# A change to a kernel

A Trainium2 kernel in Tile. Each change is traced through the code before it is run; then its result is given, and at the end why.

## The inputs

From the reference program:

~~~python
D_MODEL = 2048
BATCH = 1
SEQ = 256
DEPTH = 2
GRID_W = 64
CTX_LEN = 256
N_MIXERS = 2
N_RET_LAYERS = (DEPTH + 1) // 2
N_ATTN_LAYERS = DEPTH // 2
RET_HEADS = 8
RET_DK = D_MODEL // RET_HEADS
RET_DV = 2 * RET_DK
RET_CHUNK = 128
RET_QK_W = RET_HEADS * RET_DK
RET_V_W = RET_HEADS * RET_DV
RET_IN = 2 * RET_QK_W + 2 * RET_V_W
ATTN_HEADS = 16
ATTN_KV_HEADS = 4
ATTN_HEAD_DIM = D_MODEL // ATTN_HEADS
ATTN_GROUP = ATTN_HEADS // ATTN_KV_HEADS
WINDOW = 128
ATTN_BLOCK = 128
ATTN_Q_W = ATTN_HEADS * ATTN_HEAD_DIM
ATTN_KV_W = ATTN_KV_HEADS * ATTN_HEAD_DIM
ATTN_IN = 2 * ATTN_Q_W + 2 * ATTN_KV_W
ROPE_BASE = 10000.0
EPS = 1e-6
NEG_INF = -1e30
DEPTH_2 = 1
MEM_LEN = 256
HEAD_DIM = 128
MOBA_HEADS = 8
MOBA_BLOCK = 256
MOBA_TOPK = 3
MOBA_Q_CHUNK = 16
DIL_CONFIGS = ((128, 1), (512, 4), (2048, 16))
DIL_HEADS_PER_GROUP = 4
MEM_HEADS = 4
MEM_HEAD_DIM = 256
ROPE_THETA = 10000.0
RMS_EPS = 1e-6
NEG = -1e30
N_BRANCH = 3
W_A = MOBA_HEADS * HEAD_DIM
def setup_inputs(seed=0):
    out = dict(first_inputs(seed))
    for name, value in second_inputs(seed + 1).items():
        if name != "x":
            out[name + "_2"] = value
    return out
def setup_inputs(seed=0):
    import zlib
    import numpy as np
    out = dict(_drawn_inputs(seed))
    spreads = {}
    factors = {'ada_b': 5.337,
     'ret_norm_gain': 2.804,
     'attn_q_gain': 8.0,
     'attn_k_gain': 8.0,
     'attn_sink': 8.0,
     'norm_in_g_2': 6.421,
     'norm_mem_g_2': 8.0}
    for name, (base, spread) in spreads.items():
        noise = np.random.default_rng([zlib.crc32(name.encode()), seed]).standard_normal(out[name].shape)
        drawn = base * np.exp(spread * noise) if base else spread * noise
        out[name] = __import__('jax').numpy.asarray(drawn.astype(out[name].dtype))
    for name, factor in factors.items():
        out[name] = (out[name] * factor).astype(out[name].dtype)
    return out
~~~

## The kernel

This version passes the check below. Parts that the changes do not touch are left out, as marked.

~~~python
from collections import deque
from contextlib import ExitStack
import numpy as np
import concourse.bass as bass
import concourse.tile as tile
from concourse import mybir
from concourse._compat import with_exitstack
F16 = mybir.dt.float16
F32 = mybir.dt.float32
F32R = mybir.dt.float32r
AF = mybir.ActivationFunctionType
ALU = mybir.AluOpType
AX = mybir.AxisListType
P = 128
D = 2048
NT = 256
# ... lines 17 to 19 left out
C_ID = 0
C_RROPE = 128
C_AROPE = C_RROPE + 1024
C_SROPE = C_AROPE + 512
C_MWIN = C_SROPE + 512
# ... lines 25 to 30 left out
def _constants():
# ... lines 32 to 57 left out
    def mask(ok):
        return np.where(ok, f(0), f(NEG)).astype(f).reshape(P, -1)
    cst[:, C_MWIN : C_MWIN + 512] = mask(np.abs(d) <= 128)
    cst[:, C_MCAUS : C_MCAUS + 512] = mask(d >= 0)
    for g, (w, r) in enumerate(((128, 1), (512, 4), (2048, 16))):
        o = C_MDIL + g * 512
        cst[:, o : o + 512] = mask((d >= 0) & (d <= w) & (d % r == 0))
# ... lines 65 to 67 left out
    iot = np.stack([np.maximum(r, 0), np.maximum(-r, 0), 128 + u - p, 384 - u + p], 1)
    return cst, iot.reshape(P, -1).astype(np.float16)
class Unit:
    def __init__(self, pieces):
        self.pieces = pieces
        self.raw = None
class Step:
# ... lines 75 to 80 stand in the diff
    nc = tc.nc
    V, S, PE, G, SY = nc.vector, nc.scalar, nc.tensor, nc.gpsimd, nc.sync
    cp = ctx.enter_context(tc.tile_pool(name="cp", bufs=1))
    rg = ctx.enter_context(tc.tile_pool(name="rg", bufs=1))
    tp = ctx.enter_context(tc.tile_pool(name="tp", bufs=1))
    wp = ctx.enter_context(tc.tile_pool(name="wp", bufs=3))
    ps_g = ctx.enter_context(tc.tile_pool(name="ps_g", bufs=8, space=bass.MemoryType.PSUM))
    dp = ctx.enter_context(tc.tile_pool(name="dp", bufs=1, space=bass.MemoryType.DRAM))
    ctx.enter_context(tc.manual_schedule())
    cnt = [0]
    def nm(s):
        cnt[0] += 1
        return f"{s}_{cnt[0]}"
    def reg(i, shape, dt=F32):
        return rg.tile([P] + list(shape), dt, tag=f"c{i}", name=nm(f"c{i}"))
    def et(shape=(512,), dt=F32):
        return tp.tile([P] + list(shape), dt, tag="e", name=nm("e"), bufs=4)
    def bt(shape=(512,), dt=F32):
        return tp.tile([P] + list(shape), dt, tag="b", name=nm("b"), bufs=5)
    def rrt(shape, dt=F32):
        return tp.tile([P] + list(shape), dt, tag="rr", name=nm("rr"))
    def iot_(shape, dt=F32):
        return tp.tile([P] + list(shape), dt, tag="io", name=nm("io"))
    def st(shape):
        return tp.tile([P] + list(shape), F32, tag="s", name=nm("s"), bufs=12)
    def pg(shape=(512,)):
        return ps_g.tile([P] + list(shape), F32, tag="g", name=nm("g"))
    def pa(shape=(512,)):
        return ps_g.tile([P] + list(shape), F32, tag="g", name=nm("a"))
    def const(shape, name, dt=F32):
        return cp.tile([P] + list(shape), dt, tag=name, name=name)
    def f32(ap):
        return ap.bitcast(F32)
    def split(src, H, L):
        S.copy(H, src)
        V.tensor_sub(L, src, f32(H))
    def mm3(ps, a, b, start, stop):
        PE.matmul(ps, a[0], b[0], start=start, stop=False)
        PE.matmul(ps, a[0], b[1], start=False, stop=False)
        PE.matmul(ps, a[1], b[0], start=False, stop=stop)
    bgq = deque()
    steps = []
    def pump(n):
        while n and bgq:
            try:
                next(bgq[0])
                n -= 1
            except StopIteration:
                bgq.popleft()
    def drain():
        while bgq:
            pump(1)
    flags = set()
    def drain_until(flag):
        while flag not in flags:
            pump(1)
    def ada_unit(W, r0, c0, fn):
        steps.append(Step(Unit([(0, 512, W[r0 : r0 + 512, c0 : c0 + 512])]), None, fn))
    def gemm(W, units, cols, mode, prov, done, nt=2, interleave=None, narrow=False):
        box = {}
        mine = []
        nm_ = 4 if mode == "B" else nt
        nk = 4 * len(units)
        pack = 2 if mode == "B" and narrow else 1
        def make(hs, u, half):
            def fn(wH, wL):
                if hs == 0:
                    box["ps"] = []
                for m in range(nm_):
                    if hs == 0:
                        if pack == 1:
                            box["ps"].append(pg())
                        elif m % 2 == 0:
                            bank = pg([2, NT])
                            box["ps"] += [bank[:, 0], bank[:, 1]]
                    ps = box["ps"][m]
                    head, tail = m % pack == 0, m % pack == pack - 1
                    for q in range(2):
                        kt = 4 * u + 2 * half + q
                        first = hs == 0 and q == 0
                        last = hs * 2 + q == nk - 1
                        if mode == "B":
                            w = (wH[:, q, m * P : m * P + P], wL[:, q, m * P : m * P + P])
                            pieces = prov(kt)
                            for H, L, o, n in pieces:
                                mm3(ps[:, o : o + n], w, (H, L), first and head and o == 0, last and tail and o == pieces[-1][2])
                        else:
                            mm3(ps, prov(kt, m), (wH[:, q], wL[:, q]), first, last)
                if hs * 2 + 2 == nk:
                    done(box["ps"])
            return fn
        hs = 0
        for u in units:
            un = Unit([(o, n, W[u * 512 : u * 512 + 512, c0 : c0 + n]) for o, (c0, n) in _offs(cols)])
            for half in range(2):
                s = Step(un, half, make(hs, u, half))
                steps.append(s)
                mine.append(s)
                hs += 1
            if interleave:
                interleave()
        return mine
    def _offs(cols):
        o, r = 0, []
        for c0, n in cols:
            r.append((o, (c0, n)))
# ... lines 187 to 202 stand in the diff
        rows(v2, 48 * l, A["ada_b"][l], 48)
    rows(v2, 96, A["attn_q_gain"][0], 1)
# ... lines 205 to 219 stand in the diff
    V.memset(one32, 1.0)
    ones = const([P], "ones", F32R)
    V.tensor_copy(ones, one32)
    one64 = et([64])
    V.memset(one64, 0.0)
    V.memset(one64[:, 32:33], 1.0)
    sel = const([64], "sel", F32R)
    V.tensor_copy(sel, one64)
    cT = const([KT, 32], "cT")
    V.memset(cT, 0.0)
    vec1 = const([96], "vec1")
    vec2 = const([98], "vec2")
    ngain = vec1[:, 0:32]
    memg = vec1[:, 32:48]
    ing = vec1[:, 48:64]
    retg = vec1[:, 64:96]
    adab = vec2[:, 0:96]
    qgain = vec2[:, 96:97]
    kgain = vec2[:, 97:98]
    tv = pa([P])
    PE.transpose(tv, v1, ident)
# ... lines 241 to 264 stand in the diff
        W = A["ada_w"][l]
        def unit(u):
            def fn(raw):
                if u == 0:
                    box["ps"] = pa()
                for j in range(4):
                    PE.matmul(
# ... lines 272 to 278 left out
                if u == 3:
                    bgq.appendleft(fin())
            return fn
        def fin():
            e = et()
            S.copy(e, box["ps"])
            yield
            yield
            t = pa([4, 4, 32])
            for f in range(4):
                PE.transpose(t[:, f], e[:, f * P : f * P + P], ident)
            m = st([4, 2])
            V.tensor_reduce(m, t[:, :, :, 0:2].rearrange("p f j i -> p f i j"), axis=AX.X, op=ALU.add)
            which, f0 = c // 4, (c % 4) * 4
            b0 = l * 48 + c * 4
            dst = mods[l][which][:, f0 : f0 + 4, :]
            bias = adab[:, b0 : b0 + 4].unsqueeze(2).to_broadcast([P, 4, 2])
            if which == 1:
                gb = ngain[:, l * 16 + f0 : l * 16 + f0 + 4].unsqueeze(2).to_broadcast([P, 4, 2])
                V.tensor_tensor(m, m, bias, op=ALU.add)
                V.scalar_tensor_tensor(dst, m, 1.0, gb, op0=ALU.add, op1=ALU.mult)
            else:
                V.tensor_tensor(dst, m, bias, op=ALU.add)
            if after:
                after()
        return [lambda u=u: ada_unit(W, u * 512, c * 512, unit(u)) for u in range(4)]
    mkD = dp.tile([8, P, NT], F32, name="mkD")
    mvD = dp.tile([2, P, 1024], F32, name="mvD")
    xD = dp.tile([4, P, 4, 512], F32, name="xD")
    yD = dp.tile([8, P, 4, 512], F32, name="yD")
# ... lines 309 to 359 stand in the diff
            for t in range(4):
                PE.transpose(ps[:, t * P : t * P + P], xn[t][:, f * P : f * P + P], ident)
            if f % 2:
                S.copy(xT[f // 4][:, f % 4], ps)
            else:
                V.tensor_copy(xT[f // 4][:, f % 4], ps)
            if f % 4 == 3:
                G.dma_start(xD[f // 4], xT[f // 4])
            yield
    xH, xL = [None] * 4, [None] * 4
    def gen_h(j):
        xH[j] = reg(j, [4, 512], F32R)
        xL[j] = reg(4 + j, [4, 512], F32R)
        sh, sc, _ = mods[0]
        for k in range(4):
            kt = 4 * j + k
            t = et()
            V.tensor_tensor(t, xT[j][:, k], rb0, op=ALU.mult)
            for i in range(2):
# ... lines 379 to 390 stand in the diff
            prov=lambda kt: [(mH[kt // 8][:, kt % 8], mL[kt // 8][:, kt % 8], 0, NT)], done=done, narrow=True,
        )
    def mem_v(c):
# ... lines 394 to 400 stand in the diff
            prov=lambda kt, m: (
                mH[kt // 8][:, kt % 8, m * P : m * P + P],
                mL[kt // 8][:, kt % 8, m * P : m * P + P],
            ),
            done=done,
        )
    rW = A["ret_w_in"][0]
    iot = iot_([4, 384], F16)
    G.dma_start(iot.rearrange("p a b -> p (a b)"), A["iota"])
    def load_rrope():
        R["rope"] = rrt([2, 2, NT])
        G.dma_start(R["rope"].rearrange("p a b c -> p (a b c)"), A["consts"][:, C_RROPE : C_RROPE + 1024])
    def xprov(kt):
        return [(xH[kt // 4][:, kt % 4], xL[kt // 4][:, kt % 4], 0, 512)]
    def xprovA(kt, m):
# ... lines 416 to 429 left out
                V.tensor_tensor(raw, ps[m][:, 0:NT], R["rope"][:, 0, m % 2], op=ALU.mult)
                V.tensor_tensor(sw, sw, R["rope"][:, 1, m % 2], op=ALU.mult)
# ... lines 432 to 452 left out
    def ret_S(h):
# ... lines 454 to 462 left out
        V.tensor_tensor(G1, G1, G2, op=ALU.add)
# ... lines 464 to 466 left out
        for t in range(2):
# ... lines 468 to 478 left out
            raw = bt()
            V.scalar_tensor_tensor(raw[:, 0:NT], ps[:, 0:NT], 0.0625, G1[:, u0 : u0 + NT], op0=ALU.mult, op1=ALU.mult)
            V.scalar_tensor_tensor(raw[:, NT:512], ps[:, NT:512], 0.0625, E[:, u0 : u0 + NT], op0=ALU.mult, op1=ALU.mult)
            split(raw, PH[:, t * 512 : t * 512 + 512], PL[:, t * 512 : t * 512 + 512])
            yield
        ps = pa([2, NT])
# ... lines 485 to 490 left out
                    d == 0,
                    d == 1,
                )
        raw = bt()
        for t in range(2):
            u0 = P - P * t
# ... lines 497 to 510 stand in the diff
    def ret_PV(h):
        vH, vL, PH, PL = R["vH"], R["vL"], R["PH"], R["PL"]
        o = R["o"] = reg(13, [4, 512])
        acc = None
        for j in range(4):
            ps = pa()
# ... lines 517 to 533 left out
            S.copy(o[:, j], ps)
            sq = bt()
            S.activation(sq, ps, AF.Square)
            if acc is None:
                acc = sq
            else:
                V.tensor_tensor(acc, acc, sq, op=ALU.add)
            yield
        R["r"] = yield from sum_bc(acc, 512, 512)
        yield
    def ret_Y(h):
# ... lines 545 to 547 left out
            V.tensor_tensor(o[:, j], o[:, j], sg[:, j], op=ALU.mult)
            if j % 2:
                yield
        G.dma_start(yD[h], o)
        yield
    def at(step, fn):
# ... lines 554 to 588 stand in the diff
            t = part[name] = reg(region, [4, 512])
            for m in range(4):
                S.copy(t[:, m], ps[m])
        return done
    def part_in(name, done):
        def f(ps):
            for m in range(4):
                V.tensor_tensor(ps[m], ps[m], part[name][:, m], op=ALU.add)
            done(ps)
        return f
    def qk_cols(h):
        return [(h * 256, 256), (2048 + h * 256, 256)]
    def v_cols(h):
# ... lines 602 to 619 stand in the diff
    for h in range(8):
        if h:
            gemm(rW, range(4), qk_cols(h), "B", xprov, ret_qk_done(h), interleave=sp)
            gemm(rW, range(4), v_cols(h), "A", xprovA, ret_v_done(h), nt=4, interleave=sp)
        gemm(rW, range(4), g_cols(h), "B", xprov, ret_g_done(h), interleave=sp)
    oW = A["ret_w_out"][0]
    yH, yL = [None] * 4, [None] * 4
    X1 = {}
    ystage = deque()
# ... lines 629 to 631 left out
    def y_load(kt):
        e = (rrt if (kt // 2) % 2 == 0 else iot_)([2, 512])
        G.dma_start(e, yD[kt // 4][:, kt % 4 : kt % 4 + 2])
        ystage.append(e)
    def y_split(kt):
# ... lines 637 to 640 left out
        split(ystage.popleft(), yH[h][:, j : j + 2], yL[h][:, j : j + 2])
    def y_prefetch(base, kt0):
        gem = [s for s in steps if s.half is not None]
        for i in range(8):
            kt = kt0 + 2 * i
            b = gem[gem.index(base) + i - 2]
            at(b, lambda kt=kt: y_split(kt))
            b = gem[gem.index(base) + i - 4]
            b.post.append(lambda kt=kt: y_load(kt))
    def x1_alloc():
        drain()
        X1["l"] = [reg(8, [8, NT]), reg(9, [8, NT])]
        X1["c"] = [reg(10, [8, NT]), reg(11, [8, NT])]
        for q in range(4):
            f0 = (q % 2) * 4
            G.dma_start(X1["l"][q // 2][:, f0 : f0 + 4], xD[q][:, :, 0:NT])
            G.dma_start(X1["c"][q // 2][:, f0 : f0 + 4], xD[q][:, :, NT:512])
# ... lines 658 to 679 stand in the diff
            if c == 0:
                y_prefetch(mine[0], 16 * half)
                if half == 0:
                    at(mine[6], x1_alloc)
    while adaq:
        adaq.popleft()()
# ... lines 686 to 713 stand in the diff
        ]
    def h1pl(kt):
        return h1p(kt)[:1]
    def h1pA(kt, m):
        k = "lc"[m // 2]
        s = slice((m % 2) * P, (m % 2) * P + P)
        return (h1["H"][k][kt // 8][:, kt % 8, s], h1["L"][k][kt // 8][:, kt % 8, s])
    T = {}
    def rope_sw(dst, src, w):
        for a in range(0, P, 2 * w):
# ... lines 724 to 746 stand in the diff
            V.tensor_tensor(e[:, 0], e[:, 0], T["rope"][:, 1], op=ALU.mult)
            V.tensor_tensor(k, k, T["rope"][:, 0], op=ALU.mult)
            V.tensor_tensor(k, k, e[:, 0], op=ALU.add)
            split(kr[:, m], kH[:, m], kL[:, m])
            yield
    def at_v_done(ps):
        T["vH"] = reg(14, [4, 512], F32R)
# ... lines 754 to 770 stand in the diff
            s = slice(2 * i, 2 * i + 2)
            split(qr[:, 1, s], sq[:, 0, s], sq[:, 1, s])
        yield
        yield
        ps = pa([NT])
        for h in range(4):
            for i in range(2):
                PE.matmul(ps[0:32], sel[:, 32 - h : 64 - h], sq[:, i, h], start=h + i == 0, stop=h + i == 4)
        e = et([NT])
        S.copy(e[0:32], ps[0:32])
        sw = [et([2, NT]), et([2, NT])]
        for i in range(2):
            s = slice(2 * i, 2 * i + 2)
            rope_sw(sw[i], qr[:, 0, s], 32)
        yield
        ps = pa([2, 32])
        for t in range(2):
            PE.transpose(ps[:, t], e[0:32, t * P : t * P + P], ident[0:32, 0:32])
        rq = st([2, 4])
        S.activation(rq, ps[:, :, 0:4], AF.Sqrt, scale=1.0 / P, bias=epsb)
        V.reciprocal(rq, rq)
        V.tensor_scalar(rq, rq, SCALE, None, op0=ALU.mult)
        yield
        qHL = reg(11, [2, 4, NT], F32R)
        for h in range(4):
            w = sw[h // 2][:, h % 2]
            q = qr[:, 0, h]
            G.tensor_tensor(w, w, T["rope"][:, 1], op=ALU.mult)
            G.tensor_tensor(q, q, T["rope"][:, 0], op=ALU.mult)
            G.tensor_tensor(q, q, w, op=ALU.add)
            if h % 2:
# ... lines 802 to 808 stand in the diff
            lambda h: [(T["kH"][:, g], T["kL"][:, g])],
            lambda h, t: (T["vH"][:, t, g * P : g * P + P], T["vL"][:, t, g * P : g * P + P]),
            512, 1,
            lambda h, i: rq[:, i, h : h + 1],
            T["mask"],
            lambda h: g * 4 + h,
            lambda h, j: T["go"][:, 1, h],
            9,
        )
    def attend(nh, qf, kf, vf, nk, nd, scale, mask, sink, of, ptreg):
# ... lines 819 to 825 left out
        def scores(h):
            mx = st([2])
            qs, ks = qf(h), kf(h)
            if nk == NT:
                sb, pb = bt([2, NT]), pa([2, NT])
# ... lines 831 to 833 left out
            for i in range(2):
# ... lines 835 to 837 left out
                if nk > NT:
                    sc = scale(h, i)
# ... lines 840 to 854 left out
        def softmax(h):
# ... lines 856 to 859 left out
            if sink is not None:
                es = st([2])
# ... lines 862 to 896 left out
    def at_g_done(g):
        def done(ps):
            for m in range(4):
                S.activation(T["go"][:, 0, m], ps[m][:, 0:NT], AF.Silu)
            bgq.append(at_y(g))
        return done
    def at_y(g):
        if g == 0:
            Y1["H"] = [reg(4, [8, NT], F32R), reg(5, [8, NT], F32R)]
            Y1["L"] = [reg(6, [8, NT], F32R), reg(7, [8, NT], F32R)]
        o = T["go"][:, 1]
        for i in range(2):
            s = slice(2 * i, 2 * i + 2)
            V.tensor_tensor(o[:, s], o[:, s], T["go"][:, 0, s], op=ALU.mult)
# ... lines 911 to 926 stand in the diff
    gt1 = mods[1][2]
    def out1_done(c):
        def done(ps):
            if c == 0:
                drain()
                X2["T"] = [reg(12, [8, NT]), reg(13, [8, NT])]
                for i in range(2):
                    G.dma_start(X2["T"][i], x1D[i])
                X2["H"] = [reg(0, [8, NT], F32R), reg(1, [8, NT], F32R)]
                X2["L"] = [reg(2, [8, NT], F32R), reg(3, [8, NT], F32R)]
            for m in range(4):
                f = c * 4 + m
                x = X2["T"][f // 8][:, f % 8]
                V.scalar_tensor_tensor(x, ps[m][:, 0:NT], gt1[:, f, 0:1], x, op0=ALU.mult, op1=ALU.add)
                H, L = X2["H"][f // 8][:, f % 8], X2["L"][f // 8][:, f % 8]
                S.activation(H, x, AF.Copy, scale=ing[:, f : f + 1])
                V.scalar_tensor_tensor(L, x, ing[:, f : f + 1], f32(H), op0=ALU.mult, op1=ALU.subtract)
            for m in range(4):
                f = c * 4 + m
                x = X2["T"][f // 8][:, f % 8]
                sq = et([NT]) if f else bt([NT])
                S.activation(sq, x, AF.Square)
# ... lines 949 to 951 left out
                    V.tensor_tensor(X2["acc"], X2["acc"], sq, op=ALU.add)
# ... lines 953 to 955 left out
    def x2_norm():
# ... lines 957 to 959 left out
        rm = rrt([2, 2, NT])
# ... lines 961 to 963 left out
            V.tensor_tensor(X2["rope"][:, i], X2["rope"][:, i], rb, op=ALU.mult)
# ... lines 965 to 978 left out
        V.tensor_reduce(r, q, axis=AX.X, op=ALU.add)
        S.activation(r, r, AF.Sqrt, scale=1.0 / D, bias=epsb)
        X2["rc"] = const([2], "rc2")
        V.reciprocal(X2["rc"], r)
        yield
    pW = A["attn_w_out"][0]
    for c in range(4):
        mine = gemm(pW, range(4), [(c * 512, 512)], "B", y1p, out1_done(c), narrow=True)
        if c == 0:
            at(mine[6], drain)
    bW = A["w_in_2"][0]
    def h2p(kt):
        return [(X2["H"][kt // 8][:, kt % 8], X2["L"][kt // 8][:, kt % 8], 0, NT)]
    def h2pA(kt, m):
        s = slice(m * P, m * P + P)
        return (X2["H"][kt // 8][:, kt % 8, s], X2["L"][kt // 8][:, kt % 8, s])
    B = {}
    def rope_done(name, region):
        def done(ps):
            if name == "q":
                drain()
            t = B[name] = reg(region, [2, 4, NT], F32R)
# ... lines 1001 to 1013 stand in the diff
            t = B[name] = reg(region, [2, 2, 512], F32R)
            for m in range(2):
                H, L = t[:, 0, m], t[:, 1, m]
                rc = X2["rc"][:, m : m + 1]
                S.activation(H, ps[m], AF.Copy, scale=rc)
                V.scalar_tensor_tensor(L, ps[m], rc, f32(H), op0=ALU.mult, op1=ALU.subtract)
# ... lines 1020 to 1022 left out
    def gate_done(func, name, then=None):
        def done(ps):
            if func == AF.Sigmoid:
                drain()
            t = B[name] = iot_([4, NT])
            for m in range(4):
                V.tensor_tensor(t[:, m], ps[m][:, 0:NT], X2["rb"], op=ALU.mult)
# ... lines 1030 to 1053 left out
            V.scalar_tensor_tensor(s[:, h], ps, SCALE, B["mask"], op0=ALU.mult, op1=ALU.add)
# ... lines 1055 to 1117 left out
    def qm_done(c):
        def done(ps):
            drain()
# ... lines 1121 to 1193 left out
    M = {}
# ... lines 1195 to 1200 left out
    def proj_done(c, i):
        def done(ps):
# ... lines 1203 to 1205 left out
            acc = M["acc"]
# ... lines 1207 to 1219 left out
    for c in range(4):
        for i, (o, W, n, pr) in enumerate(
            ((15360, A["w_proj_m_2"][0], 2, ymp), (13312, A["w_proj_b_2"][0], 1, ybp), (11264, A["w_proj_a_2"][0], 2, yap))
        ):
            gemm(bW, range(4), [(o + c * 512, 512)], "B", h2p, gate_done(AF.Sigmoid, "gate"), narrow=True)
            gemm(W, range(n), [(c * 512, 512)], "B", pr, proj_done(c, i), narrow=True)
            if c == 0 and i == 0:
                steps[-2 * n].pre.append(lambda: drain())
# ... lines 1228 to 1231 left out
    def fin_done(c):
        def done(ps):
# ... lines 1234 to 1243 left out
            if c == 3:
                r, r2 = st([2]), st([2])
# ... lines 1246 to 1259 left out
    units = []
# ... lines 1261 to 1268 left out
            u.raw = wp.tile([P, 4, 512], F32, tag="raw", name=nm("raw"))
# ... lines 1270 to 1274 left out
    def split_to(n, last):
        while state[0] < min(n, len(products)):
# ... lines 1277 to 1280 left out
            H = wp.tile([P, 2, 512], F32R, tag="wH", name=nm("wH"))
            L = wp.tile([P, 2, 512], F32R, tag="wL", name=nm("wL"))
            split(s.unit.raw[:, 2 * s.half : 2 * s.half + 2], H, L)
            s.w = (H, L)
            state[0] += 1
    for i, s in enumerate(steps):
        if stop is not None and i >= stop:
# ... lines 1288 to 1290 left out
        if s.half is not None:
            state[1] += 1
        split_to(state[1] + 2, u + 2)
        for f in s.pre:
            f()
        if s.half is None:
            s.fn(s.unit.raw)
        else:
            s.fn(*s.w)
# ... lines 1300 to 1306 stand in the diff
_INS = [
    'x', 'c', 'ctx', 'c_ctx', 'norm_gain', 'ada_w', 'ada_b', 'ret_w_in', 'ret_decay_logit_fwd',
    'ret_decay_logit_bwd', 'ret_norm_gain', 'ret_w_out', 'attn_w_in', 'attn_q_gain', 'attn_k_gain',
    'attn_sink', 'attn_w_out', 'mem_2', 'norm_in_g_2', 'norm_mem_g_2', 'w_in_2', 'w_mem_kv_2',
    'w_proj_a_2', 'w_proj_b_2', 'w_proj_m_2', 'w_out_2', 'norm_final_g_2',
]
_OUTS = [((1, 256, 2048), 'float32')]
def kernel(**inputs):
# ... lines 1315 to 1317 left out
    from concourse import mybir as _mybir
    from concourse.bass_utils import run_bass_kernel_spmd as _run
    nc = _bacc.Bacc("TRN2", target_bir_lowering=False, num_devices=1)
    arrays, args = {}, {}
    def add(name, a):
        arrays[f"in_{name}_dram"] = a
        args[name] = nc.dram_tensor(f"in_{name}_dram", a.shape, _mybir.dt.from_np(a.dtype), kind="ExternalInput").ap()
    for name in _INS:
        add(name, _np.ascontiguousarray(inputs[name]))
# ... lines 1327 to 1335 left out
~~~

## The check

Each version is built for the chip and then run in the instruction-level simulator with its race detector on. The run must end, and the outputs must be finite and agree with the reference within bounds. A version can fail by a data race, a semaphore race, a deadlock, NaN or inf, wrong values, a read of memory that it has not written, or a refusal by the build. The simulator fills memory that was never written with NaN and refuses most reads of bytes that still belong to an earlier tile. Tile gives a tile its slot at its first write; tiles of one tag take their slots in the order in which the code first writes them, while other ready work may be reordered; a deadlock over slots is found when the kernel is built.

## Change 1, to the kernel above

~~~diff
--- before.py
+++ after.py
@@ -75,6 +75,7 @@
     def __init__(self, unit, half, fn):
         self.unit, self.half, self.fn = unit, half, fn
         self.pre, self.post = [], []
+        self.rate = 1
         self.w = None
 @with_exitstack
 def kernel_body(ctx: ExitStack, tc: tile.TileContext, A: dict, out: bass.AP, tap=None, stop=None):
@@ -187,16 +188,21 @@
             o += n
         return r
     ident = const([P], "ident")
-    SY.dma_start(ident, A["consts"][:, C_ID : C_ID + P])
-    v1 = tp.tile([P, P], F32, tag="b", name="v1", bufs=5)
-    v2 = tp.tile([P, P], F32, tag="b", name="v2", bufs=5)
+    v1 = bt([P])
+    v2 = bt([P])
     def rows(t, r0, ap, n):
-        SY.dma_start(t[r0 : r0 + n, :], ap.rearrange("(r p) -> r p", p=P))
+        S.dma_start(t[r0 : r0 + n, :], ap.rearrange("(r p) -> r p", p=P))
     rows(v1, 0, A["c"][0], 16)
     rows(v1, 16, A["c_ctx"], 16)
+    rows(v1, 64, A["norm_mem_g_2"], 16)
+    SY.dma_start(ident, A["consts"][:, C_ID : C_ID + P])
+    nat = [reg(i, [D]) for i in (0, 1)]
+    xn = [reg(i, [D]) for i in (2, 3, 6, 7)]
+    for t in range(2):
+        for k in range(2):
+            SY.dma_start(nat[t][:, k * 1024 : k * 1024 + 1024], A["mem_2"][0, t * P : t * P + P, k * 1024 : k * 1024 + 1024])
     for l in range(2):
         rows(v1, 32 + 16 * l, A["norm_gain"][l], 16)
-    rows(v1, 64, A["norm_mem_g_2"], 16)
     rows(v1, 80, A["norm_in_g_2"][0], 16)
     rows(v1, 96, A["ret_norm_gain"][0], 32)
     for l in range(2):
@@ -205,15 +211,9 @@
     rows(v2, 97, A["attn_k_gain"][0], 1)
     sinkb = const([16], "sinkb")
     lg = const([16], "lg")
-    SY.dma_start(sinkb, A["attn_sink"].to_broadcast([P, 16]))
-    SY.dma_start(lg[:, 0:8], A["ret_decay_logit_fwd"].to_broadcast([P, 8]))
-    SY.dma_start(lg[:, 8:16], A["ret_decay_logit_bwd"].to_broadcast([P, 8]))
-    nat = [reg(i, [D]) for i in (0, 1)]
-    xn = [reg(i, [D]) for i in (2, 3, 6, 7)]
-    for t in range(2):
-        G.dma_start(nat[t], A["mem_2"][0, t * P : t * P + P, :])
-    for t in range(4):
-        G.dma_start(xn[t], A["x" if t < 2 else "ctx"][0, (t % 2) * P : (t % 2) * P + P, :])
+    S.dma_start(sinkb, A["attn_sink"].to_broadcast([P, 16]))
+    S.dma_start(lg[:, 0:8], A["ret_decay_logit_fwd"].to_broadcast([P, 8]))
+    S.dma_start(lg[:, 8:16], A["ret_decay_logit_bwd"].to_broadcast([P, 8]))
     epsb = const([1], "epsb")
     V.memset(epsb, EPS)
     one32 = et([P])
@@ -241,24 +241,29 @@
     for i in range(2):
         S.activation(cT[:, :, i], tv[:, 16 * i : 16 * i + 16], AF.Silu)
     V.tensor_copy(vec1, tv[:, 32:128])
-    tv2 = pa([P])
-    PE.transpose(tv2[:, 0:98], v2[0:98, :], ident[0:98, 0:98])
-    V.tensor_copy(vec2, tv2[:, 0:98])
-    a0, a1, a2, a3 = et([16]), et([16]), et([16]), et([16])
-    V.tensor_scalar(a0, lg, -1.0, None, op0=ALU.mult)
-    V.tensor_tensor(a0, a0, lg, op=ALU.max)
-    S.activation(a0, a0, AF.Exp, scale=-1.0)
-    V.tensor_scalar(a1, a0, 2.0, None, op0=ALU.add)
-    V.reciprocal(a1, a1)
-    V.tensor_tensor(a0, a0, a1, op=ALU.mult)
-    V.tensor_tensor(a1, a0, a0, op=ALU.mult)
-    V.tensor_scalar(a2, a1, 1.0 / 15, 1.0 / 13, op0=ALU.mult, op1=ALU.add)
-    for k in (11, 9, 7, 5, 3, 1):
-        V.tensor_tensor(a2, a2, a1, op=ALU.mult)
-        V.tensor_scalar(a2, a2, 1.0 / k, None, op0=ALU.add)
-    V.tensor_tensor(a2, a2, a0, op=ALU.mult)
-    V.tensor_scalar(a3, lg, 0.0, None, op0=ALU.min)
-    V.scalar_tensor_tensor(lg, a2, -2.0, a3, op0=ALU.mult, op1=ALU.add)
+    def gen_vectors():
+        tv2 = pa([P])
+        PE.transpose(tv2[:, 0:98], v2[0:98, :], ident[0:98, 0:98])
+        V.tensor_copy(vec2, tv2[:, 0:98])
+        yield
+        log_sigmoid()
+        yield
+    def log_sigmoid():
+        a0, a1, a2, a3 = et([16]), et([16]), et([16]), et([16])
+        V.tensor_scalar(a0, lg, -1.0, None, op0=ALU.mult)
+        V.tensor_tensor(a0, a0, lg, op=ALU.max)
+        S.activation(a0, a0, AF.Exp, scale=-1.0)
+        V.tensor_scalar(a1, a0, 2.0, None, op0=ALU.add)
+        V.reciprocal(a1, a1)
+        V.tensor_tensor(a0, a0, a1, op=ALU.mult)
+        V.tensor_tensor(a1, a0, a0, op=ALU.mult)
+        V.tensor_scalar(a2, a1, 1.0 / 15, 1.0 / 13, op0=ALU.mult, op1=ALU.add)
+        for k in (11, 9, 7, 5, 3, 1):
+            V.tensor_tensor(a2, a2, a1, op=ALU.mult)
+            V.tensor_scalar(a2, a2, 1.0 / k, None, op0=ALU.add)
+        V.tensor_tensor(a2, a2, a0, op=ALU.mult)
+        V.tensor_scalar(a3, lg, 0.0, None, op0=ALU.min)
+        V.scalar_tensor_tensor(lg, a2, -2.0, a3, op0=ALU.mult, op1=ALU.add)
     mods = [[const([KT, 2], f"mod{l}{j}") for j in range(3)] for l in range(2)]
     def ada_chunk(l, c, after=None):
         box = {}
@@ -309,51 +314,55 @@
     x1D = dp.tile([2, P, 8, NT], F32, name="x1D")
     mH = [reg(12, [8, NT], F32R), reg(13, [8, NT], F32R)]
     mL = [reg(14, [8, NT], F32R), reg(15, [8, NT], F32R)]
-    def row_rstd(tiles, n, name):
-        q = const([n, 4], name)
+    def row_sums(tile_, q):
+        for k in range(4):
+            j = et()
+            S.activation(j, tile_[:, k * 512 : k * 512 + 512], AF.Square, accum_out=q[:, k : k + 1])
+    def row_rstd(r, q, n):
+        t = st([n])
+        V.tensor_reduce(t, q, axis=AX.X, op=ALU.add)
+        S.activation(t, t, AF.Sqrt, scale=1.0 / D, bias=epsb)
+        V.reciprocal(r, t)
+    def spread_rows(dst, r, n):
+        ps = pa()
         for t in range(n):
-            for k in range(4):
-                j = et()
-                S.activation(j, tiles[t][:, k * 512 : k * 512 + 512], AF.Square, accum_out=q[:, t, k : k + 1])
-        r = st([n])
-        V.tensor_reduce(r, q, axis=AX.X, op=ALU.add)
-        S.activation(r, r, AF.Sqrt, scale=1.0 / D, bias=epsb)
-        r2 = st([n])
-        V.reciprocal(r2, r)
-        return r2
-    def gen_mem():
-        r = row_rstd(nat, 2, "mq")
-        for t in range(2):
-            V.tensor_scalar(nat[t], nat[t], r[:, t : t + 1], None, op0=ALU.mult)
-        yield
-        for f2 in range(8):
-            ps = pa([2, NT])
-            for i in range(2):
-                f = 2 * f2 + i
-                for t in range(2):
-                    PE.transpose(ps[:, i, t * P : t * P + P], nat[t][:, f * P : f * P + P], ident)
-            for i in range(2):
-                f = 2 * f2 + i
-                H, L = mH[f // 8][:, f % 8], mL[f // 8][:, f % 8]
-                S.activation(H, ps[:, i], AF.Copy, scale=memg[:, f : f + 1])
-                V.scalar_tensor_tensor(L, ps[:, i], memg[:, f : f + 1], f32(H), op0=ALU.mult, op1=ALU.subtract)
-            if f2 == 7:
-                flags.add("mem")
-            yield
-    xT = [reg(i, [4, 512]) for i in (8, 9, 10, 11)]
-    rb0 = rrt([512])
-    def gen_x():
-        r = row_rstd(xn, 4, "xq")
-        dg = []
-        for t in range(4):
             d_ = bt([P])
             V.tensor_scalar(d_, ident, r[:, t : t + 1], None, op0=ALU.mult)
-            dg.append(d_)
-        yield
-        ps = pa()
+            PE.matmul(ps[:, t * P : t * P + P], f32(ones), d_, start=True, stop=True)
+        S.copy(dst, ps[:, 0 : n * P])
+    rbs = rrt([2, 512])
+    rb0, rbm = rbs[:, 0], rbs[:, 1, 0:NT]
+    rcm = const([2], "rcm")
+    for f2 in range(8):
+        ps = pa([2, NT])
+        for i in range(2):
+            f = 2 * f2 + i
+            for t in range(2):
+                PE.transpose(ps[:, i, t * P : t * P + P], nat[t][:, f * P : f * P + P], ident)
+        for i in range(2):
+            f = 2 * f2 + i
+            H, L = mH[f // 8][:, f % 8], mL[f // 8][:, f % 8]
+            S.activation(H, ps[:, i], AF.Copy, scale=memg[:, f : f + 1])
+            V.scalar_tensor_tensor(L, ps[:, i], memg[:, f : f + 1], f32(H), op0=ALU.mult, op1=ALU.subtract)
+    def gen_mem():
+        q = const([2, 4], "mq")
+        for t in range(2):
+            row_sums(nat[t], q[:, t])
+            yield
+        row_rstd(rcm, q, 2)
+        yield
+        spread_rows(rbm, rcm, 2)
+        yield
+    xT = [reg(i, [4, 512]) for i in (8, 9, 10, 11)]
+    def gen_x():
+        q = const([4, 4], "xq")
         for t in range(4):
-            PE.matmul(ps[:, t * P : t * P + P], f32(ones), dg[t], start=True, stop=True)
-        S.copy(rb0, ps)
+            row_sums(xn[t], q[:, t])
+            yield
+        r = st([4])
+        row_rstd(r, q, 4)
+        yield
+        spread_rows(rb0, r, 4)
         yield
         for f in range(16):
             ps = pa()
@@ -379,12 +388,14 @@
                 h = t[:, i * NT : i * NT + NT]
                 V.tensor_scalar(h, h, sc[:, kt, i : i + 1], sh[:, kt, i : i + 1], op0=ALU.mult, op1=ALU.add)
             split(t, xH[j][:, k], xL[j][:, k])
+            if k == 3:
+                flags.add(f"h{j}")
             yield
     def mem_k(c):
         def done(ps):
             for m in range(4):
                 e = et([NT])
-                S.copy(e, ps[m][:, 0:NT])
+                V.tensor_tensor(e, ps[m], rbm, op=ALU.mult)
                 G.dma_start(mkD[c * 4 + m], e)
         return dict(
             W=A["w_mem_kv_2"][0], cols=[(c * 512, 512)], mode="B",
@@ -394,7 +405,7 @@
         def done(ps):
             for m in range(2):
                 e = et()
-                S.copy(e, ps[m])
+                S.activation(e, ps[m], AF.Copy, scale=rcm[:, m : m + 1])
                 G.dma_start(mvD[m][:, c * 512 : c * 512 + 512], e)
         return dict(
             W=A["w_mem_kv_2"][0], cols=[(1024 + c * 512, 512)], mode="A",
@@ -497,14 +508,14 @@
             V.scalar_tensor_tensor(raw[:, t * NT : t * NT + NT], ps[:, t], 0.0625, E[:, u0 : u0 + NT], op0=ALU.mult, op1=ALU.mult)
         split(raw, PH[:, 1024:1536], PL[:, 1024:1536])
         yield
-    def sum_bc(acc, n, w):
+    def sum_bc(acc, n, w, r=None):
         aH, aL = bt([w], F32R), bt([w], F32R)
         split(acc, aH, aL)
         yield
         ps = pa([w])
         PE.matmul(ps, ones, aH, start=True, stop=False)
         PE.matmul(ps, ones, aL, start=False, stop=True)
-        r = bt([w])
+        r = bt([w]) if r is None else r
         S.activation(r, ps, AF.Sqrt, scale=1.0 / n, bias=epsb)
         V.reciprocal(r, r)
         return r
@@ -554,35 +565,30 @@
         step.pre.append(fn)
     ada0 = [ada_chunk(0, c) for c in range(12)]
     ada1 = [ada_chunk(1, c) for c in range(12)]
-    def run_now(lst):
-        for f in lst:
-            f()
     bgq.append(gen_mem())
-    bgq.append(gen_x())
-    def spread(queue, every=1):
-        k = [0]
-        def f():
-            k[0] += 1
-            if queue and k[0] % every == 0:
-                queue.popleft()()
+    bgq.append(gen_vectors())
+    def spread(queue):
+        def f(n=1):
+            for _ in range(n):
+                if queue:
+                    queue.popleft()()
         return f
-    def ada_pair(j):
-        return deque(ada0[4 + j] + ada0[j])
     def queue_h(j):
         bgq.append(gen_h(j))
-    q0, q1 = ada_pair(0), ada_pair(1)
-    for _ in range(8):
-        q0.popleft()()
-    s0 = len(steps)
-    gemm(units=range(4), interleave=spread(q1), **mem_k(0))
-    steps[s0].pre.append(lambda: drain_until("mem"))
-    gemm(units=range(4), interleave=spread(q1), **mem_k(1))
-    gemm(units=range(4), **mem_v(0))
-    gemm(units=range(4), **mem_v(1))
-    s1 = len(steps)
-    steps[s1 - 16].pre.append(lambda: queue_h(0))
-    steps[s1 - 8].pre.append(lambda: queue_h(1))
-    q2, q3 = ada_pair(2), ada_pair(3)
+    def x_load(t):
+        SY.dma_start(xn[t], A["x" if t < 2 else "ctx"][0, (t % 2) * P : (t % 2) * P + P, :])
+    aq = deque(f for c in (4, 0, 5, 1, 6, 2, 7, 3) for f in ada0[c])
+    sp = spread(aq)
+    mine = []
+    for kw in (mem_k(0), mem_k(1), mem_v(0), mem_v(1)):
+        mine += gemm(units=range(4), interleave=sp, **kw)
+    for t in range(4):
+        at(mine[4 + 2 * t], lambda t=t: x_load(t))
+    at(mine[13], lambda: bgq.append(gen_x()))
+    at(mine[18], lambda: queue_h(0))
+    steps[-1].post.append(lambda: queue_h(1))
+    for s in steps:
+        s.rate = 2
     part = {}
     def part_out(name, region):
         def done(ps):
@@ -602,18 +608,18 @@
         return [(4096 + h * 512, 512)]
     def g_cols(h):
         return [(8192 + h * 512, 512)]
-    for _ in range(4):
-        q2.popleft()()
+    sp(4)
     s2 = len(steps)
-    gemm(rW, range(0, 2), qk_cols(0), "B", xprov, part_out("qk", 13), interleave=lambda: run_now([q2.popleft(), q2.popleft()]))
-    steps[s2].pre.append(lambda: drain())
-    gemm(rW, range(0, 2), v_cols(0), "A", xprovA, part_out("v", 12), nt=4, interleave=lambda: run_now([q3.popleft(), q3.popleft()]))
-    steps[-1].post.append(lambda: queue_h(2))
-    while q3:
-        q3.popleft()()
+    gemm(rW, range(0, 2), qk_cols(0), "B", xprov, part_out("qk", 13), interleave=lambda: sp(4))
+    at(steps[s2], drain)
+    steps[s2 + 5].post.append(lambda: queue_h(2))
+    w2 = iter((3, 1))
+    gemm(rW, range(0, 2), v_cols(0), "A", xprovA, part_out("v", 12), nt=4, interleave=lambda: sp(next(w2)))
+    steps[-1].post.append(lambda: queue_h(3))
     s3 = len(steps)
     gemm(rW, range(2, 4), qk_cols(0), "B", xprov, part_in("qk", ret_qk_done(0)))
-    steps[s3].pre.append(lambda: (drain(), queue_h(3), drain(), load_rrope()))
+    at(steps[s3], lambda: drain_until("h2"))
+    at(steps[s3 + 2], lambda: (drain_until("h3"), drain(), load_rrope()))
     gemm(rW, range(2, 4), v_cols(0), "A", xprovA, part_in("v", ret_v_done(0)), nt=4)
     adaq = deque(x for c in ada0[8:12] + ada1 for x in c)
     sp = spread(adaq)
@@ -658,22 +664,48 @@
     gt0 = mods[0][2]
     def out0_done(c, half):
         def done(ps):
-            for m in range(4):
-                f = c * 4 + m
-                for i, k in enumerate("lc"):
-                    x = X1[k][f // 8][:, f % 8]
+            xs = {k: [X1[k][(c * 4 + m) // 8][:, (c * 4 + m) % 8] for m in range(4)] for k in "lc"}
+            def add(i, k):
+                for m in range(4):
+                    f = c * 4 + m
                     V.scalar_tensor_tensor(
-                        x, ps[m][:, i * NT : i * NT + NT], gt0[:, f, i : i + 1], x, op0=ALU.mult, op1=ALU.add
+                        xs[k][m], ps[m][:, i * NT : i * NT + NT], gt0[:, f, i : i + 1], xs[k][m], op0=ALU.mult, op1=ALU.add
                     )
+            def sums(i, k):
+                if c == 0 and i == 0:
+                    X1["acc"] = bt([2, NT])
+                for m in range(4):
+                    a = X1["acc"][:, i]
+                    if c + m == 0:
+                        S.activation(a, xs[k][m], AF.Square)
+                    else:
+                        sq = et([NT])
+                        S.activation(sq, xs[k][m], AF.Square)
+                        V.tensor_tensor(a, a, sq, op=ALU.add)
+            add(0, "l")
+            if half and c == 3:
+                sqrt_table()
+                sums(0, "l")
+                g = h1_norm(0, "l")
+                next(g)
+                add(1, "c")
+                for _ in g:
+                    pass
+                for kt in range(4):
+                    h1_make(kt, 0, "l")
+                sums(1, "c")
+                for i in range(2):
+                    G.dma_start(x1D[i], X1["l"][i])
+                bgq.append(h1_norm(1, "c"))
+            else:
+                add(1, "c")
                 if half:
-                    sq = et() if f else bt()
-                    for i, k in enumerate("lc"):
-                        S.activation(sq[:, i * NT : i * NT + NT], X1[k][f // 8][:, f % 8], AF.Square)
-                    if f == 0:
-                        X1["acc"] = sq
-                    else:
-                        V.tensor_tensor(X1["acc"], X1["acc"], sq, op=ALU.add)
+                    sums(0, "l")
+                    sums(1, "c")
         return done
+    def sqrt_table():
+        d_ = st([1])
+        S.activation(d_, epsb, AF.Sqrt)
     for half in range(2):
         for c in range(4):
             mine = gemm(oW, range(4 * half, 4 * half + 4), [(c * 512, 512)], "B", yprov, out0_done(c, half), interleave=sp)
@@ -686,28 +718,21 @@
     aW = A["attn_w_in"][0]
     h1 = {}
     SCALE = P ** -0.5
-    def h1_begin():
-        drain()
-        h1["H"] = {"l": [reg(0, [8, NT], F32R), reg(1, [8, NT], F32R)], "c": [reg(4, [8, NT], F32R), reg(5, [8, NT], F32R)]}
-        h1["L"] = {"l": [reg(2, [8, NT], F32R), reg(3, [8, NT], F32R)], "c": [reg(6, [8, NT], F32R), reg(7, [8, NT], F32R)]}
-        for i in range(2):
-            G.dma_start(x1D[i], X1["l"][i])
-        g = sum_bc(X1["acc"], D, 512)
-        try:
-            while True:
-                next(g)
-        except StopIteration as e:
-            h1["r"] = e.value
-        for kt in range(4):
-            h1_make(kt)
-    def h1_make(kt):
+    def h1_norm(i, k):
+        if i == 0:
+            h1["r"] = bt([2, NT])
+            h1["H"], h1["L"] = {}, {}
+        o = 4 * i
+        h1["H"][k] = [reg(o, [8, NT], F32R), reg(o + 1, [8, NT], F32R)]
+        h1["L"][k] = [reg(o + 2, [8, NT], F32R), reg(o + 3, [8, NT], F32R)]
+        yield from sum_bc(X1["acc"][:, i], D, NT, h1["r"][:, i])
+        yield
+    def h1_make(kt, i, k):
         sh, sc, _ = mods[1]
-        t = et()
-        for i, k in enumerate("lc"):
-            h = t[:, i * NT : i * NT + NT]
-            V.tensor_tensor(h, X1[k][kt // 8][:, kt % 8], h1["r"][:, i * NT : i * NT + NT], op=ALU.mult)
-            V.tensor_scalar(h, h, sc[:, kt, i : i + 1], sh[:, kt, i : i + 1], op0=ALU.mult, op1=ALU.add)
-            split(h, h1["H"][k][kt // 8][:, kt % 8], h1["L"][k][kt // 8][:, kt % 8])
+        h = et([NT])
+        V.tensor_tensor(h, X1[k][kt // 8][:, kt % 8], h1["r"][:, i], op=ALU.mult)
+        V.tensor_scalar(h, h, sc[:, kt, i : i + 1], sh[:, kt, i : i + 1], op0=ALU.mult, op1=ALU.add)
+        split(h, h1["H"][k][kt // 8][:, kt % 8], h1["L"][k][kt // 8][:, kt % 8])
     def h1p(kt):
         return [
             (h1["H"][k][kt // 8][:, kt % 8], h1["L"][k][kt // 8][:, kt % 8], i * NT, NT) for i, k in enumerate("lc")
@@ -724,23 +749,20 @@
             S.copy(dst[a : a + w], src[a + w : a + 2 * w])
             S.copy(dst[a + w : a + 2 * w], src[a : a + w])
     def at_k_done(ps):
-        rm = rrt([2, 2, NT])
-        T["rope"], T["mask"] = rm[:, 0], rm[:, 1]
-        G.dma_start(T["rope"].rearrange("p a b -> p (a b)"), A["consts"][:, C_AROPE : C_AROPE + 512])
-        G.dma_start(T["mask"].rearrange("p a b -> p (a b)"), A["consts"][:, C_MWIN : C_MWIN + 512])
-        kr = T["kr"] = reg(8, [4, 512])
-        ks = T["ks"] = reg(9, [4, 512])
+        kr = T["kr"] = reg(9, [4, 512])
         for m in range(4):
-            S.activation(kr[:, m], ps[m], AF.Copy, scale=kgain)
-            S.activation(ks[:, m], ps[m], AF.Square)
+            S.copy(kr[:, m], ps[m])
         bgq.append(at_k())
     def at_k():
-        kr, ks = T["kr"], T["ks"]
+        kr = T["kr"]
         kH = T["kH"] = reg(12, [4, 512], F32R)
         kL = T["kL"] = reg(13, [4, 512], F32R)
         for m in range(4):
-            r = yield from sum_bc(ks[:, m], P, 512)
-            V.tensor_tensor(kr[:, m], kr[:, m], r, op=ALU.mult)
+            sq = bt()
+            S.activation(sq, kr[:, m], AF.Square)
+            r = yield from sum_bc(sq, P, 512)
+            V.scalar_tensor_tensor(kr[:, m], kr[:, m], kgain, r, op0=ALU.mult, op1=ALU.mult)
+            yield
             e = et([2, NT])
             rope_sw(e[:, 0], kr[:, m, 0:NT], 32)
             k = kr[:, m, 0:NT]
@@ -754,17 +776,25 @@
         T["vL"] = reg(15, [4, 512], F32R)
         for m in range(4):
             split(ps[m], T["vH"][:, m], T["vL"][:, m])
+        bgq.append(at_core(0))
     def at_q_done(g):
         def done(ps):
             drain()
+            if g == 0:
+                rm = rrt([2, 2, NT])
+                T["rope"], T["mask"] = rm[:, 0], rm[:, 1]
+                G.dma_start(T["rope"].rearrange("p a b -> p (a b)"), A["consts"][:, C_AROPE : C_AROPE + 512])
+                G.dma_start(T["mask"].rearrange("p a b -> p (a b)"), A["consts"][:, C_MWIN : C_MWIN + 512])
             T["go"] = reg(8, [2, 4, NT])
             qr = T["qr"] = reg(10, [2, 4, NT])
             for m in range(4):
                 S.activation(qr[:, 0, m], ps[m][:, 0:NT], AF.Copy, scale=qgain)
                 S.activation(qr[:, 1, m], ps[m][:, 0:NT], AF.Square)
-            bgq.append(at_core(g))
+            if g:
+                bgq.append(at_prep(g))
+                bgq.append(at_core(g))
         return done
-    def at_core(g):
+    def at_prep(g):
         qr = T["qr"]
         sq = reg(11, [2, 4, NT], F32R)
         for i in range(2):
@@ -802,7 +832,10 @@
                 s = slice(h - 1, h + 1)
                 split(qr[:, 0, s], qHL[:, 0, s], qHL[:, 1, s])
         yield
-        yield
+        T["q"], T["rq"] = qHL, rq
+        yield
+    def at_core(g):
+        qHL, rq = T["q"], T["rq"]
         yield from attend(
             4,
             lambda h: [(qHL[:, 0, h], qHL[:, 1, h])],
@@ -911,16 +944,25 @@
             f = g * 4 + 2 * i
             split(o[:, s], Y1["H"][f // 8][:, f % 8 : f % 8 + 2], Y1["L"][f // 8][:, f % 8 : f % 8 + 2])
             yield
-    base = len(steps)
-    gemm(aW, range(4), [(2048, 512)], "B", h1p, at_k_done)
-    at(steps[base], h1_begin)
+    def at_g(g):
+        gemm(aW, range(4), [(3072 + g * 512, 512)], "B", h1pl, at_g_done(g), narrow=True)
+    def at_q(g):
+        return gemm(aW, range(4), [(g * 512, 512)], "B", h1pl, at_q_done(g), narrow=True)
+    mine = at_q(0)
+    mine += gemm(aW, range(4), [(2048, 512)], "B", h1p, at_k_done)
     for i in range(6):
         for q in range(2):
-            steps[base + i].pre.append(lambda kt=4 + 2 * i + q: h1_make(kt))
+            at(mine[i], lambda kt=4 + 2 * i + q: h1_make(kt, 0, "l"))
+    at(mine[3], drain)
+    for i in range(8):
+        for q in range(2):
+            at(mine[3 + i], lambda kt=2 * i + q: h1_make(kt, 1, "c"))
+    mine[10].post.append(lambda: bgq.append(at_prep(0)))
     gemm(aW, range(4), [(2560, 512)], "A", h1pA, at_v_done, nt=4)
-    for g in range(4):
-        gemm(aW, range(4), [(g * 512, 512)], "B", h1pl, at_q_done(g), narrow=True)
-        gemm(aW, range(4), [(3072 + g * 512, 512)], "B", h1pl, at_g_done(g), narrow=True)
+    at_g(0)
+    for g in range(1, 4):
+        at_q(g)
+        at_g(g)
     X2 = {}
     def y1p(kt):
         return [(Y1["H"][kt // 8][:, kt % 8], Y1["L"][kt // 8][:, kt % 8], 0, NT)]
@@ -1001,13 +1043,18 @@
             bgq.appendleft(rope_evac(ps, t))
         return done
     def rope_evac(ps, t):
-        for m in range(4):
-            e = et([2, NT])
-            rope_sw(e[:, 0], ps[m][:, 0:NT], 64)
-            V.tensor_tensor(e[:, 1], ps[m][:, 0:NT], X2["rope"][:, 0], op=ALU.mult)
-            V.tensor_tensor(e[:, 0], e[:, 0], X2["rope"][:, 1], op=ALU.mult)
-            V.tensor_tensor(e[:, 1], e[:, 1], e[:, 0], op=ALU.add)
-            split(e[:, 1], t[:, 0, m], t[:, 1, m])
+        es = [None] * 4
+        for m in range(6):
+            if m >= 2:
+                split(es[m - 2][:, 1], t[:, 0, m - 2], t[:, 1, m - 2])
+            if 1 <= m < 5:
+                e, p = es[m - 1], ps[m - 1]
+                V.tensor_tensor(e[:, 1], p, X2["rope"][:, 0], op=ALU.mult)
+                V.tensor_tensor(e[:, 0], e[:, 0], X2["rope"][:, 1], op=ALU.mult)
+                V.tensor_tensor(e[:, 1], e[:, 1], e[:, 0], op=ALU.add)
+            if m < 4:
+                es[m] = et([2, NT])
+                rope_sw(es[m][:, 0], ps[m], 64)
             yield
     def v2_done(name, region, then=None):
         def done(ps):
@@ -1300,7 +1347,7 @@
         load_to(u + 4)
         for f in s.post:
             f()
-        pump(1)
+        pump(s.rate)
     drain()
     if tap:
         tap(locals())
~~~

### Trace

1. Hunks in diff order:
 - `Step` gets `rate`.
 - `v1`, `v2` become `bt([P])` (tag b); their row loads move to the scalar queue; `nat` loads are split in two; the `xn` loads leave setup.
 - The `tv2` and log-sigmoid work becomes `gen_vectors` (vec2, lg, four tag-e tiles).
 - `row_sums`, `spread_rows` are new, and `row_rstd` is rewritten. `rbs` takes tag rr, `rcm` is new, and the mem transposes run at setup without the row factor.
 - `gen_h` sets flags `h0`..`h3`. `mem_k` multiplies by `rbm`; `mem_v` scales by `rcm`.
 - `sum_bc` can take its result tile.
 - The ada order and the h queueing are rewritten.
 - `out0_done` now contains the norm. `h1_begin` goes; `h1_norm` and `h1_make(kt, i, k)` come.
 - `at_k` squares from `kr`. `at_core` is split into `at_prep` and `at_core`. The q gemm of group 0 precedes the k gemm.
 - `rope_evac` is pipelined over 6 trips. The loop pumps `s.rate`.

2. Are all rows of `v1` written? The ranges are 0-15, 16-31, 32-63, 64-79, 80-95 and 96-127: 128 rows. `v2` gets 0-95, 96 and 97, and the transpose reads 0:98. Both are complete.

3. Is vec2 written before a `fin` reads `adab`? `fin` enters by `bgq.appendleft`, so it can overtake `gen_vectors`. Steps are 0,1 gemm, 2 ada, 3,4 gemm, 5 ada, up to ada unit 3 at step 11. The pump gives 2 resumes a step. `gen_mem` has 4 yields (two sums, rstd, spread) and `gen_vectors` 2, so both are through their work after step 2, long before step 11. Closed by the count.

4. Is `rbm` written before `mem_k` reads it? The first `done` is at step 10, and `gen_mem` ended its work after step 1. `ps[m]` is `bank[:, 0]` or `bank[:, 1]`, [P,256], because `mem_k` passes `narrow=True`; `rbm` is `rbs[:, 1, 0:NT]`, also 256 wide. In `mem_v` the output partitions are tokens m*128.., so `rcm[:, m : m + 1]` is the right factor. The row factor commutes with the contraction over D, so values hold. `spread_rows` with n=2 writes columns 0:256 of its bank and copies 0:256.

5. `log_sigmoid` takes four tag-e tiles, and bufs is 4. Is another live? No ada `fin` exists before step 11, and the setup and `row_sums` tiles have no later reader. It fits. Tag b then holds at most v1, v2 and two `d_`.

6. Loads of `xn` are issued at mine[4], [6], [8], [10]; `gen_x` is queued at mine[13]. xH[0] and xH[1] reuse c0 and c1, whose last readers are in `gen_mem`; xH[2], xH[3], xL[2], xL[3] reuse c2, c3, c6, c7, last read by the transposes of `gen_x`, ahead in the deque. No overlap remains.

7. The ada units: `aq` holds 32. The mem gemms take 16 (chunks 4, 0, 5, 1), `sp(4)` takes chunk 6, the qk gemm takes 2 then 7, and the v gemm takes 3 then 1 units of chunk 3. h0 is queued at mine[18], after 9 ada steps, so chunks 4 and 0 are out. h1 follows chunk 1. h2 is at `steps[s2 + 5].post`: steps s2+2..s2+5 are chunk 2. h3 follows the last unit of chunk 3. Each final `fin` is in front of its `gen_h`. `sp` is rebound later, but `interleave()` is called inside `gemm` at once.

8. The first half gemm reads kt 0..7 after `at(steps[s2], drain)`, so h0 and h1 are complete. At s3 `drain_until("h2")` precedes kt 8; s3+2 is unit 3, half 0, kt 12, preceded by `drain_until("h3")`. The flag is set after the fourth split. Then `load_rrope` takes the rr slot after the last read of `rb0`. Each read has its writer in front.

9. `out0_done` with c=3, half=1: does `h1_norm(0)` take c0..c3 too early? All matmuls of that gemm are issued before `done`, and the y splits fall in the two steps before c=0 and in the steps of c=0, so every printed reader of y tiles is earlier in the program. The register numbers of yH/yL are left out. Tag b holds acc, h1["r"], aH and aL: 4 of 5. PSUM holds 4 gemm banks plus 1. `adaq` has 64 units and the head gemms offer 88 slots, so mods[1] is complete. `x1D` is stored after `add(0, "l")` of all chunks.

10. `h1pl(kt)` evaluates `h1p(kt)`, which indexes h1["H"]["c"]. Does the key exist at mine[0]? `bgq.append(h1_norm(1, "c"))` runs in the last out0 step. That step's `pump(1)` reaches the first yield in `sum_bc`, after the dictionary entries. The deque is otherwise empty, since `x1_alloc` drained it and the ada units ended in the head loop. The key exists.

11. Trips of h1_make: for l, mine[0] makes 4,5 and mine[5] makes 14,15; step i reads 2i, 2i+1. For c, mine[3] drains the norm and makes 0,1; mine[6] makes 6,7; mine[10] makes 14,15. The k gemm starts at mine[8] and reads kt 14 at mine[15]. All are made in time.

12. Does `qr = reg(10)` at mine[7] strand X1["c"][0]? That tile is kt 0..7, last read at mine[6]. X1["c"][1] in c11 is last read in mine[10].pre, and `at_prep(0)`, which takes `reg(11)`, is queued in mine[10].post. `reg(9)` for kr comes at mine[15]; X1["l"][1] was last read at mine[5] and by the store. c8 is first written by at_core or at_g_done. No slot cycle forms.

13. The deque order is at_prep(0), at_k, at_core(0), at_y(0). T["q"] and T["rq"] are set before `at_core(0)` starts, and kH/kL/vH are complete. T["rope"] is loaded at mine[7], before prep and at_k. For g≥1 the leading `drain()` ends the former group. In at_k tag b peaks at sq, aH, aL, r: 4, with h1["r"] last read at mine[10]. The gain times the reciprocal norm is unchanged, because squares come from the ungained copy.

14. `rope_evac`: trip 0 fills es[0]; trip 2 splits es[0], computes es[1], fills es[2]; trip 5 splits es[3]. Two tag-e tiles live across a yield, of 4. It goes in by `appendleft`, so a suspended generator may hold others; those lines are left out, as are the gemm calls whose `narrow` makes `ps[m]` 256 wide. Nothing printed contradicts either.

15. Weighing: the riskiest new accesses are the reuse of c10 and c11, closed by the trip counts at mine[6] and mine[10], and the "c" key, closed by the pump after the last out0 step. The remainder is the unseen neighbourhood of `rope_evac`. The forecast is that the version passes.

Verdict before the run: it passes the check (chance of passing: 84 in 100).

### Result

The version passed the check.

## Why change 1 passed

A near version deadlocked:

~~~text
DeadlockException: Deadlock detected!
Tile raw_1608_12243 (needed by I-12244, InstDMACopy from kernel.py::1320) is waiting for a slot of tag 'raw' of pool 'wp' (bufs=3); all of that tag's slots are held by raw_1567_11884, raw_1578_11972, raw_1595_12096.
Tile c11_1586_12025 (needed by I-12026, InstTensorCopy from kernel.py::116) is waiting for a slot of tag 'c11' of pool 'rg' (bufs=1); all of that tag's slots are held by c11_1300_9705.
If the tiles on a line above must be live at the same time, raise bufs= for their tag or give some of them another tag.
  line 1381, in kernel: with _tile.TileContext(nc) as tc:
~~~

From that version to this one:

~~~diff
--- before.py
+++ after.py
@@ -566,7 +566,4 @@
     ada0 = [ada_chunk(0, c) for c in range(12)]
     ada1 = [ada_chunk(1, c) for c in range(12)]
-    def run_now(lst):
-        for f in lst:
-            f()
     bgq.append(gen_mem())
     bgq.append(gen_vectors())
@@ -590,5 +587,5 @@
     at(mine[13], lambda: bgq.append(gen_x()))
     at(mine[18], lambda: queue_h(0))
-    at(mine[31], lambda: queue_h(1))
+    steps[-1].post.append(lambda: queue_h(1))
     for s in steps:
         s.rate = 2
@@ -794,6 +791,6 @@
                 S.activation(qr[:, 0, m], ps[m][:, 0:NT], AF.Copy, scale=qgain)
                 S.activation(qr[:, 1, m], ps[m][:, 0:NT], AF.Square)
-            bgq.append(at_prep(g))
             if g:
+                bgq.append(at_prep(g))
                 bgq.append(at_core(g))
         return done
@@ -961,4 +958,5 @@
         for q in range(2):
             at(mine[3 + i], lambda kt=2 * i + q: h1_make(kt, 1, "c"))
+    mine[10].post.append(lambda: bgq.append(at_prep(0)))
     gemm(aW, range(4), [(2560, 512)], "A", h1pA, at_v_done, nt=4)
     at_g(0)
~~~

The riskiest reuse is slot c11. `x1_alloc` puts `X1["c"][1]` there, holding kt 8 to 15, and `at_prep` takes `sq = reg(11, [2, 4, NT], F32R)`. The last printed readers are the `h1_make(kt, 1, "c")` calls: `mine[7]` makes kt 8 and 9, and `mine[10]` makes 14 and 15 in its pre list.

This version queues `at_prep(0)` by `mine[10].post.append(...)`, and `if g:` keeps `at_q_done(0)` from queueing it. The first `split` into `sq` is therefore written after every reader of the old tile.

The near version queued `at_prep(0)` in `at_q_done(0)`, at `mine[7]`. Its deque had just been drained, so the pump of that step started it. The copy into the new c11 was then written ahead of the reads for kt 10 to 15. Those reads free the slot but stood later in the program. The message matches: `c11_1586_12025`, needed by an InstTensorCopy, waits for `c11_1300_9705`; that the latter is `X1["c"][1]` follows from the code. The `raw` line is likely a consequence, with weight loads stalled behind splits.

The deciding rule: with bufs=1 and under `tc.manual_schedule()`, a tile's first write must not come before the previous tile's last reader in program order where that reader stands, on its engine, behind the write or behind work that waits for it.

On a chip. No chip run of this version is shown, and a pass in the simulator leaves that open.

The trace in hindsight. The forecast was right. Step 12 decided it: it placed the last read of c11 in "mine[10].pre" and the start of `at_prep(0)` in `mine[10].post`, which is the ordering the near version lacked. Step 13 adds the resulting deque order. Step 9 left the register numbers of yH and yL open, and step 14 rested on left-out lines for the `narrow` calls and for other holders of tag e. The pass settles these doubts for the build and the simulator only. Step 10 took the deque to be empty through the out0 steps with some lines left out, and the pass agrees with it.

To carry over. When a generator that takes a single-slot register is queued from a completion callback, find the first pump that can start it, and check that every read of the slot's previous tile, those hung on later steps' pre lists included, is written before that pump.
